# A change to a kernel

A Trainium2 kernel in raw Bass. Each change is traced through the code before it is run; then its result is given, and at the end why.

## The inputs

From the reference program:

~~~python
D_MODEL = 1024
BATCH = 1
SEQ = 512
DEPTH = 2
CHUNK = 64
Q_BLOCK = 128
EPS = 1e-6
NEG = -1e30
FOX_HEADS = 4
FOX_DIM = 64
DIFF_HEADS = 4
DIFF_QK = 64
DIFF_V = 2 * DIFF_QK
MLA_HEADS = 4
MLA_NOPE = 64
MLA_ROPE = 32
MLA_V = 64
MLA_Q_RANK = 256
MLA_KV_RANK = 128
ROPE_THETA = 10000.0
D_FF = 2816
CONV_W = 3
MIX_WIDTH = FOX_HEADS * FOX_DIM + DIFF_HEADS * DIFF_V + MLA_HEADS * MLA_V
IN_SIZES = (FOX_HEADS * FOX_DIM, FOX_HEADS * FOX_DIM, FOX_HEADS * FOX_DIM, FOX_HEADS,
            DIFF_HEADS * 2 * DIFF_QK, DIFF_HEADS * 2 * DIFF_QK, DIFF_HEADS * DIFF_V,
            MLA_Q_RANK, MLA_KV_RANK, MLA_ROPE)
IN_COLS = sum(IN_SIZES)
GRID_W = 64
CTX_LEN = 256
N_MIXERS = 4
F32 = jnp.float32
ML_HEADS = 4
ML_DK = 256
ML_DV = 512
ML_QK = ML_HEADS * ML_DK
ML_INNER = ML_HEADS * ML_DV
ML_CHUNK = 64
ML_SPLITS = (ML_QK, 2 * ML_QK, 2 * ML_QK + ML_INNER, 2 * ML_QK + 2 * ML_INNER, 2 * ML_QK + 3 * ML_INNER)
ML_PROJ = 2 * ML_QK + 3 * ML_INNER + 4 * ML_HEADS
def setup_inputs(seed=0):
    out = dict(first_inputs(seed))
    for name, value in second_inputs(seed + 1).items():
        if name != "x":
            out[name + "_2"] = value
    return out
def setup_inputs(seed=0):
    import zlib
    import numpy as np
    out = dict(_drawn_inputs(seed))
    spreads = {}
    factors = {'diff_norm_g': 3.795,
     'q_norm_g': 8.0,
     'kv_norm_g': 8.0,
     'ln2_g': 2.869,
     'conv_b': 2.844,
     'final_g': 2.731,
     'ada_b_2': 4.021,
     'norm_g_2': 8.0,
     'ml_head_g_2': 8.0,
     'at_q_g_2': 8.0,
     'at_k_g_2': 8.0,
     'at_sink_2': 8.0}
    for name, (base, spread) in spreads.items():
        noise = np.random.default_rng([zlib.crc32(name.encode()), seed]).standard_normal(out[name].shape)
        drawn = base * np.exp(spread * noise) if base else spread * noise
        out[name] = __import__('jax').numpy.asarray(drawn.astype(out[name].dtype))
    for name, factor in factors.items():
        out[name] = (out[name] * factor).astype(out[name].dtype)
    return out
~~~

## The kernel

This version passes the check below. Parts that the changes do not touch are left out, as marked.

~~~python
from contextlib import ExitStack
import math
import numpy as np
import concourse.bass as bass
from concourse import mybir
F32 = mybir.dt.float32
F32R = mybir.dt.float32r
ALU = mybir.AluOpType
ACT = mybir.ActivationFunctionType
AX_X = mybir.AxisListType.X
P = 128
D = 1024
# ... lines 13 to 125 left out
ASB, ATT, ATV, AKR, AKH, AKL, AQS, APT, AZ = 0, 4096, 5504, 7040, 8576, 10112, 11648, 15744, 20864
# ... lines 127 to 175 left out
def program(nc, wts, prm, tab1, tab3, xt, ct, cv, out, known):
# ... lines 177 to 196 left out
    with ExitStack() as ctx:
# ... lines 198 to 346 left out
        apt = arena[:, APT:APT + 5120].rearrange("p (a k h b) -> p a k h b", a=2, k=5, h=4)
# ... lines 348 to 375 left out
        before = {t: (order[i - 1] if i else None) for i, t in enumerate(order)}
# ... lines 377 to 412 left out
        def _(pe):
            sems = {"act": act_done, "dve": dve_done, "pool": pool_done}
            readers = {}
            def claim(banks, *reader):
                for b in banks:
                    if b in readers and readers[b] != reader:
                        pe.wait_ge(sems[readers[b][0]], at(*readers[b]))
                    readers[b] = reader
# ... lines 421 to 494 left out
            def stir(b, n, by=idn):
                if b in readers:
                    reader = readers.pop(b)
                    pe.wait_ge(sems[reader[0]], at(*reader))
                for _ in range(n):
                    nc.tensor.matmul(ps[:, b, 0:128], by, by, start=True, stop=True)
            def norm(tag):
# ... lines 502 to 507 left out
                claim([b], "act", "ln", tag)
                chain(ps[:, b, :w], [(ones[:], scratch(tag)[1][:, :w])], ("norm", tag))
            pe.wait_ge(pool_done, at("pool", "ones"))
            for l in range(DEPTH):
                if l == 0:
                    stir(6, 24, ones[:])
                def h_ready(k):
                    pe.wait_ge(dve_done, at("dve", "hl", ("ln1", l), k))
                for m in range(2):
                    claim([m], "dve", "cn", l, m)
# ... lines 518 to 520 left out
                claim([2], "dve", "cn", l, 2)
                claim([3], "dve", "kr", l)
# ... lines 523 to 527 left out
                def tile_part(x, n, b, k0, kn):
                    (u, _, _, v), = views((x, l, n))
                    if k0 == 0:
                        claim([b], "dve", x + "l", l, n)
                    product(ps[:, b, :], lat(slice(0, 128)), [(u, k0, kn, [r[:, k0:k0 + kn, :] for r in v])],
                            *([(x, l, n), ("used", u)] if k0 + kn == KT else []), start=k0 == 0, stop=k0 + kn == KT)
                def value_tile(j, t, b, k0=0, kn=KT):
                    us = views(("v", l, j))
                    if k0 == 0:
                        claim([b], "act", "v", l, j, t)
# ... lines 538 to 547 left out
                claim([4], "dve", "rsc", l)
# ... lines 549 to 556 left out
                def turn_out(k, b, *blocks):
                    claim([b], "dve", "ot", l, k, blocks[-1] // 3)
# ... lines 559 to 568 left out
                def out_part(part, m, b):
# ... lines 570 to 572 left out
                    claim([b], "dve", *name)
# ... lines 574 to 576 left out
                def fill1(s):
# ... lines 578 to 582 left out
                    if s in MV_STEPS:
# ... lines 584 to 587 left out
                        claim([6], "act", "mv", l, x)
# ... lines 589 to 594 left out
                    if s in MQ_STEPS:
# ... lines 596 to 601 left out
                        claim([b], "dve", "mq", l, r)
                        chain(ps[:, b, :], [(w[:, k, 128 * r:128 * r + 128], cn[:, k, :]) for k in range(2)],
                              ("mq", l, r), *([("used", n)] if r == 3 else []))
                    if s in MK_STEPS:
# ... lines 606 to 608 left out
                        claim([b], "act", "mk", l, h)
# ... lines 610 to 619 left out
                for s in range(nu + 4):
                    if s < nu:
# ... lines 622 to 636 left out
                        claim([s % 3], "dve", "sm", l, s)
# ... lines 638 to 645 left out
                    if u in TASK_NO:
# ... lines 647 to 652 left out
                        claim([3 + tb], *(("act",) if tb else ("dve",)), "pt", l, u)
# ... lines 654 to 658 left out
                    if u in TASK_NO:
# ... lines 660 to 666 left out
                        claim([5], "dve", "o", l, u)
# ... lines 668 to 683 left out
                for j in range(FT):
                    for i in range(2):
                        claim([up_bank(2 * j + i)], "dve", "conv", l, 2 * j + i)
# ... lines 687 to 692 left out
                for j in range(4):
                    b = 2 * (j % 2)
                    for i in range(2):
                        claim([b + i], "dve", "xd", l, 2 * j + i)
# ... lines 697 to 706 left out
            def claim_pair(p, *reader):
                claim([2 * p, 2 * p + 1], *reader)
# ... lines 709 to 712 left out
            for i in range(2):
                claim([2 * i, 2 * i + 1], "act", "mqk", 0, i)
# ... lines 715 to 720 left out
            claim([4, 5], "dve", "glf")
# ... lines 722 to 773 left out
            def values(h):
# ... lines 775 to 778 left out
                for x in range(4):
                    unit(us, x, outs, lambda t: claim([banks[t]], "act", "mv2", h, t))
# ... lines 781 to 851 left out
            def mixed_out(f, j, half, ready=None):
# ... lines 853 to 859 left out
                                     rows(side(i), lambda k, c=c: g_hs[f][:, k - 8 * f, c],
                                          lambda k, c=c: g_ls[:, k - 8 * f, c]), [(nm, f, m)]))
                def claimed(n):
                    m, b = 2 * j + n // 2, 2 * MO_PAIRS[f][(2 * j + n // 2) % 4]
                    claim([b + n % 2], "dve", ("xmc", "xml")[n % 2], f, m)
                if ready is None:
                    unit(us, half, outs, claimed)
                    return
                u, k0, kn, v = us[half]
                for i in range(kn):
                    ready(k0 + i)
                    part = [(u, k0 + i, 1, [r[:, i:i + 1, :] for r in v])]
                    for n, (dst, pairs, names_) in enumerate(outs):
                        end = i == kn - 1
                        product(dst, pairs, part, *(names_ if end else []),
                                *([("used", u)] if end and n == 3 else []), start=False, stop=end)
            for h in range(ML_H):
                if h:
                    project_qk(h, 0)
                    head_norm(h - 1)
                project_qk(h, 1)
                if h == 2:
                    pe.wait_ge(dve_done, at("dve", "gl", 7))
                    for j, half in MO_ORDER[0]:
                        mixed_out(0, j, half)
                values(h)
                scores(h)
                gate_tile(4 * h, 1, 2)
                weight_sums(h)
                gate_tile(4 * h + 1, 1, 2)
                weight_rows(h)
                gate_tile(4 * h + 2, 1, 2)
                gate_tile(4 * h + 3, 0, 3)
                head_rows(h)
            pe.wait_ge(dve_done, at("dve", "gl", 11))
            mixed_out(1, 0, 0)
            head_norm(3)
            mixed_out(1, 1, 0)
            mixed_out(1, 0, 1, lambda k: pe.wait_ge(dve_done, at("dve", "gl", k)))
            for j, half in MO_ORDER[1][3:6]:
                mixed_out(1, j, half)
            def last_mixed(nm, c, x, i, *more):
                us = [views(("mo", 1, 3, n))[0] for n in range(2)]
                b = 2 * MO_PAIRS[1][2 + i] + (nm == "xml")
                if x == 0:
                    claim([b], "dve", nm, 1, 6 + i)
                product(ps[:, b, 0:c.stop - c.start],
                        rows(side(i), lambda k: g_hs[1][:, k - 8, c], lambda k: g_ls[:, k - 8, c]), [us[x]],
                        *([(nm, 1, 6 + i)] if x else []), *([("used", us[x][0])] if i and nm == "xmc" else []),
                        start=x == 0, stop=x == 1)
            for x in range(2):
                for i in range(2):
                    last_mixed("xml", slice(TC, TA), x, i)
            last_mixed("xmc", slice(0, TC), 0, 0)
            last_mixed("xmc", slice(0, TC), 0, 1)
            last_mixed("xmc", slice(0, TC), 1, 0)
            norm(("mL", 1))
            last_mixed("xmc", slice(0, TC), 1, 1)
            stir(0, 8)
            def ha_ready(k):
                pe.wait_ge(dve_done, at("dve", "hl", ("mL", 1), k))
            for t in range(NT):
                claim([t], "act", "aq", 0, t)
            project(("aq", 0), [(ps[:, t, 0:256], lat_toks(t), [("aq", 0, t)]) for t in range(NT)], ha_ready)
            norm(("mC", 1))
            turns = [2, 3, 4, 5, 0, 1]
            for j in range(2):
                def ready_kv(x, j=j):
                    if j == 0 and x == 4:
                        for m in range(KT):
                            pe.wait_ge(dve_done, at("dve", "hl", ("mC", 1), m))
                    claim([4 * (1 - j) + x % 4], "act", "akv", j, turns[x])
                project(("akv", j), [(ps[:, 4 * (1 - j) + x % 4, 0:256], ctx_toks(t) if t < 2 else lat_toks(t - 2),
                                      [("akv", j, t)]) for x, t in enumerate(turns)], claims=ready_kv)
            def turn_keys(g, part, b):
                claim([b], "dve", "ktl", g, part)
                if part == 0:
                    pe.wait_ge(dve_done, at("dve", "kr2"))
                for x in range(2 if part else 4):
                    last = nc.tensor.transpose(ps[:, b, 128 * x:128 * x + 128],
# ... lines 940 to 945 stand in the diff
                for x in range(2):
                    last = nc.tensor.transpose(ps[:, b, 128 * x:128 * x + 128], atq[:, t, 128 * x:128 * x + 128], idn)
                last.then_inc(pe_done, tick("pe", ("qt", g, t)))
            def gate_half(g, i, half, b):
                us = views(("az", g))
                if half == 0:
                    claim([b], "act", "az", 2 * g + i)
                names_ = [("az", 2 * g + i)] if half else []
                names_ += [("used", us[half][0])] if i else []
                product(ps[:, b, :], lat(side(i)), [us[half]], *names_, start=half == 0, stop=half == 1)
            gate_half(0, 0, 0, 6)
            gate_half(0, 0, 1, 6)
            turn_keys(0, 0, 0)
            turn_keys(0, 1, 1)
            for t in range(NT):
                turn_queries(0, t, 2 + t)
            gate_half(0, 1, 0, 7)
            gate_half(0, 1, 1, 7)
            def out_part(m, b, k0, *names_, start, stop):
                (u, first, kn, v), = views(("ao", m // 2, k0 // 4))
                o, n = k0 - first, 4 if k0 == 0 or (start and stop) else 2
                product(ps[:, b, :], lat(side(m % 2)), [(u, k0, n, [r[:, o:o + n, :] for r in v])],
                        *names_, *([("used", u)] if m % 2 and stop else []), start=start, stop=stop)
            def fill(s):
                g, r = divmod(s, 16)
                if g < AT_KV - 1:
                    n = g + 1
                    if r in AQ_STEPS:
                        t, us = AQ_STEPS.index(r), views(("aq", n))
                        claim([7], "act", "aq", n, t)
                        product(ps[:, 7, 0:256], lat_toks(t), us, ("aq", n, t),
                                *([("used", x[0]) for x in us] if t == NT - 1 else []))
                    if r == 5:
                        turn_keys(n, 0, 6)
                    if r == 9:
                        turn_keys(n, 1, 6)
                    if r in AZ_STEPS:
                        i, half = divmod(AZ_STEPS.index(r), 2)
                        gate_half(n, i, half, 7)
                    for t, b in QT_STEPS.get(r, []):
                        turn_queries(n, t, b)
                elif r in AO_STEPS:
                    m = AO_STEPS.index(r)
                    if m == 0:
                        pe.wait_ge(pool_done, at("pool", "aol", 3))
                    claim([7], "dve", "xa0", m)
                    out_part(m, 7, 0, ("xa0", m), start=True, stop=True)
            nu = AT_H * NT
            out_bank = [2, 3, 7, 0, 4, 5, 6, 1]
            def begin_out(m):
                claim([out_bank[m]], "dve", "xa", m)
                out_part(m, out_bank[m], 4, start=True, stop=False)
            for s in range(nu + 5):
                n = s // 4 - 2
                last_read = ("dve", "ag1", n) if s % 4 == 0 and n >= 0 else ("dve", "asm", s)
                if s < nu:
                    g, i, h = s // 16, s // 4 % 4, s % 4
                    ks, ke = max(0, i - 1), min(NT, i + 2)
                    b, nl = 2 * (s % 2), 128 * (ke - ks)
                    if s % 16 == 0:
                        pe.wait_ge(dve_done, at("dve", "ktl", g, 1))
                    if s % 4 == 0:
                        pe.wait_ge(dve_done, at("dve", "qtl", g, i))
                    claim([b, b + 1], *last_read)
                    q = aqs_t[:, g % 2, h // 2, h % 2, 128 * i:128 * i + 128]
                    for dst, first, w in ((ps[:, b, 512 - nl:512], TC + 128 * ks, nl), (ps[:, b + 1, 0:TC], 0, TC)):
                        nc.tensor.matmul(dst, q, akh[:, g % 2, first:first + w], start=True, stop=False)
                        last = nc.tensor.matmul(dst, q, akl[:, g % 2, first:first + w], start=False, stop=True)
                    last.then_inc(pe_done, tick("pe", ("as", s)))
                if s % 4 == 0 and n >= 0:
                    if s >= nu:
                        claim([1], *last_read)
                    pe.wait_ge(dve_done, at("dve", "ad", n))
                    for x in range(2):
                        last = nc.tensor.matmul(ps[:, 1, 256 + 128 * x:384 + 128 * x],
                                                arcb[:, n % 2, 128 * x:128 * x + 128], idn, start=True, stop=True)
# ... lines 1022 to 1027 stand in the diff
                        last = nc.tensor.transpose(ps[:, 4 + j // 4, 128 * (j % 4):128 * (j % 4) + 128],
                                                   asb[:, u % 4, 128 * j:128 * j + 128], idn)
                    last.then_inc(pe_done, tick("pe", ("at", u)))
                if s >= 7 and s % 4 in (3, 0):
                    n = (s - 7) // 4
                    g, i = divmod(n, 4)
                    pairs = [(atv[:, t, 128 * (g // 2):128 * (g // 2) + 128],
                              apt[:, n % 2, k].rearrange("p h b -> p (h b)")) for k, t in enumerate(keys_of(i))]
                    if s % 4 == 3:
                        pe.wait_ge(act_done, at("act", "apt", 4 * n + 3))
                        pe.wait_ge(dve_done, at("dve", "apt", 4 * n + 2))
                        claim([6], "dve", "ag3", n)
                        chain(ps[:, 6, :], pairs[:2], ("apv0", n), stop=False)
                    else:
                        chain(ps[:, 6, :], pairs[2:], ("apv", n), start=False)
                if s < nu:
                    fill(s)
                else:
                    if s == nu:
# ... lines 1047 to 1052 stand in the diff
                    out_part(m, out_bank[m], 6, ("xa", m), start=False, stop=True)
                else:
                    claim([out_bank[m]], "dve", "xa", m)
                    out_part(m, out_bank[m], 4, ("xa", m), start=True, stop=True)
        @block.scalar
        def _(act):
            def split(key, part=slice(None)):
                for u in units_of[key][part]:
                    n, k0, kn, w, sn = units_w[u]
                    act.wait_ge(loaded(u), loads(u))
                    if sn >= SPLIT_SLOTS:
                        act.wait_ge(pe_done, at("pe", "used", unit_of_split[sn - SPLIT_SLOTS]))
                    nc.scalar.activation(wh[:, sn % SPLIT_SLOTS, :kn * w], raw(u)[:, :kn * w],
                                         ACT.Copy).then_inc(act_done, tick("act", ("hi", u)))
            def square(tag, m, key=None, scale=1.0):
                src, nt, w, _ = norms[tag]
                if key:
                    act.wait_ge(dve_done, at("dve", *key, m))
                prev = before[tag]
                if m == 0 and prev:
                    act.wait_ge(pe_done, at("pe", "norm", prev))
                if m in (1, 2) and prev:
                    act.wait_ge(dve_done, at("dve", *last_scaled(prev)))
                if m >= 3:
                    act.wait_ge(pool_done, at("pool", "acc", tag, m - 2))
                sq, acc, _ = scratch(tag)
                dst = acc[:, :w] if m == 0 else sq[:, m % 2, :w]
                nc.scalar.activation(dst, src[:, m, :], ACT.Square, scale=scale).then_inc(
                    act_done, tick("act", ("sq", tag, m)))
            def high(tag, dst, j=0, tiles=None):
                _, nt, w, _ = norms[tag]
                sq = scratch(tag)[0]
                for m in tiles or range(nt):
                    act.wait_ge(dve_done, at("dve", "ht", tag, m))
                    if tag[0] in ("mC", "mL"):
                        nc.scalar.activation(dst[:, m, :], sq[:, m % 2, :w], ACT.Identity,
                                             bias=modv[:, tag[1], m, j:j + 1]).then_inc(
                            act_done, tick("act", ("hh", tag, m)))
                    else:
                        nc.scalar.activation(dst[:, m, :], sq[:, m % 2, :w], ACT.Copy).then_inc(
                            act_done, tick("act", ("hh", tag, m)))
            def root(tag):
                _, nt, w, width = norms[tag]
                act.wait_ge(pe_done, at("pe", "norm", tag))
                if before[tag]:
                    act.wait_ge(dve_done, at("dve", *last_scaled(before[tag])))
                rs = scratch(tag)[2][:, :w]
                nc.scalar.activation(rs, ps[:, norm_bank(tag), :w], ACT.Ln,
                                     bias=col("eps2" if tag == ("mL", 0) else "eps"), scale=1.0 / width).then_inc(
                    act_done, tick("act", ("ln", tag)))
                act.wait_ge(act_done, now("act"))
                nc.scalar.activation(rs, rs, ACT.Exp, scale=-0.5).then_inc(
                    act_done, tick("act", ("rstd", tag)))
            def load_exp_ln():
                nc.scalar.preload_act_table_set("natural_log_exp_and_others")
            def high_x(tag, *tiles):
                for m in tiles:
                    if tag == ("ln1", 0):
                        act.wait_ge(x_loaded[m // 2], 16)
                    elif tag[0] == "ln1":
                        act.wait_ge(dve_done, at("dve", "xd", tag[1] - 1, m))
                    else:
                        act.wait_ge(dve_done, at("dve", "xo", tag[1], 2, m))
                        if m >= 6:
                            act.wait_ge(pe_done, at("pe", "xo", tag[1], 2, KT - 1))
                    nc.scalar.activation(hH[:, m, :], xL[:, m, :], ACT.Identity,
                                         scale=col(tag[0], 8 * tag[1] + m)).then_inc(
                        act_done, tick("act", ("hh", tag, m)))
            def square_x(*tiles):
                for m in tiles:
                    nc.scalar.activation(x_sq[:, m, :], xL[:, m, :], ACT.Square).then_inc(
                        act_done, tick("act", ("sq", ("ln1", 0), m)))
            act.dma_start(prmt[:, 0:HEAD], prm[:, 0:HEAD]).then_inc(prm_loaded, 16)
            load_exp_ln()
            for l in range(DEPTH):
                if l:
                    act.dma_start(arena[:, 0:TAB1], tab1).then_inc(tab1_loaded, 16)
                else:
                    act.wait_ge(prm_loaded, 16)
                    high_x(("ln1", l), 0, 1)
# ... lines 1133 to 1676 left out
            for s in range(nu + 3):
# ... lines 1678 to 1691 left out
                if 0 <= u < nu and u % 2:
# ... lines 1693 to 1696 left out
                    nc.scalar.activation(apt[:, n % 2, 0:k, u % 4, :],
                                         psf[:, 2048:2048 + 128 * k].rearrange("p (k b) -> p k b", k=k),
                                         ACT.Copy).then_inc(act_done, tick("act", ("apt", u)))
# ... lines 1700 to 1705 left out
            for m in range(KT):
                act.wait_ge(dve_done, at("dve", "xa", m))
# ... lines 1708 to 1710 left out
        def _(dve):
# ... lines 1712 to 2327 left out
            for s in range(nu + 5):
# ... lines 2329 to 2351 left out
                if 0 <= u < nu and u % 2 == 0:
# ... lines 2353 to 2356 left out
                    V.tensor_copy(apt[:, n % 2, 0:k, u % 4, :],
                                  psf[:, 2048:2048 + 128 * k].rearrange("p (k b) -> p k b", k=k)).then_inc(
                        dve_done, tick("dve", ("apt", u)))
# ... lines 2360 to 2378 left out
            for m in range(KT):
                dve.wait_ge(pe_done, at("pe", "xa", m))
                V.scalar_tensor_tensor(out=xL[:, m, :], in0=ps[:, [2, 3, 7, 0, 4, 5, 6, 1][m], :],
                                       scalar=modv[:, 1, 16 + m, 0:1], in1=xL[:, m, :], op0=ALU.mult,
                                       op1=ALU.add).then_inc(dve_done, tick("dve", ("xa", m)))
# ... lines 2384 to 2691 left out
~~~

## The check

Each version is built for the chip and then run in the instruction-level simulator with its race detector on. The run must end, and the outputs must be finite and agree with the reference within bounds. A version can fail by a data race, a semaphore race, a deadlock, NaN or inf, wrong values, a read of memory that it has not written, or a refusal by the build. The simulator fills memory that was never written with NaN and refuses most reads of bytes that still belong to an earlier tile. The race detector takes semaphore waits and drains, with what follows from them, as order. Queue order serves between TensorE's matmuls and transposes, except in the row-tile case below; on another engine it does not order a compute instruction's write after an earlier compute instruction's read, whatever the distance. It also counts as data races, when nothing orders them, two engines on one PSUM bank and 32-partition quadrant, reads included; two matmuls from different row tiles of one tiling mode into one bank and quadrant; and two Pool instructions in which different Q7 cores both read or both write the same 16 partitions, the cores being counted from each operand's start partition. A wait on an engine's compute instruction covers its earlier compute instructions. Most reads of SBUF or PSUM bytes last written under another tensor's name are refused, padding included.

## Change 1, to the kernel above

~~~diff
--- before.py
+++ after.py
@@ -940,6 +940,8 @@
                                                akr[:, 4 * part + x, 128 * (g // 2):128 * (g // 2) + 128], idn)
                 last.then_inc(pe_done, tick("pe", ("kt", g, part)))
             def turn_queries(g, t, b):
+                if t == 0 and g:
+                    stir(b, 18)
                 claim([b], "dve", "qtl", g, t)
                 if t == 0:
                     pe.wait_ge(dve_done, at("dve", "qr", g))
@@ -1022,6 +1024,8 @@
                     last.then_inc(pe_done, tick("pe", ("ar", n)))
                 u = s - 3
                 if 0 <= u < nu:
+                    if s % 16 in (14, 15):
+                        stir(4, 9)
                     pe.wait_ge(act_done, at("act", "aexp", u))
                     claim([4, 5], *(("act",) if u % 2 else ("dve",)), "apt", u)
                     for j in range(len(keys_of(u // 4 % 4))):
@@ -1047,6 +1051,7 @@
                         pe.wait_ge(pool_done, at("pool", "aol", 5))
                     for m in {nu: [0], nu + 1: [1, 2], nu + 2: [3], nu + 3: [4, 5]}.get(s, []):
                         begin_out(m)
+            stir(out_bank[6], 20)
             pe.wait_ge(dve_done, at("dve", "aol", 6, 15))
             for m in range(KT):
                 if m < 6:
~~~

### Trace

1. Hunks in order.
 - `turn_queries`: for `t == 0 and g`, adds `stir(b, 18)` before `claim([b], "dve", "qtl", g, t)`. It touches bank b, columns 0:128, and the `readers` entry of b.
 - Attention loop, `0 <= u < nu`: for `s % 16 in (14, 15)`, adds `stir(4, 9)` before the `aexp` wait and `claim([4, 5], ...)`. It touches bank 4, columns 0:128.
 - After the loop: adds `stir(out_bank[6], 20)` before the wait on `("aol", 6, 15)`.

2. The helper: `if b in readers: reader = readers.pop(b); pe.wait_ge(...)`, then n matmuls `ps[:, b, 0:128], by, by, start=True, stop=True`. It has no `then_inc` and no `tick`, so no PE count moves. Operands are `idn`, 128 columns, output 512 bytes per partition inside one bank. `stir(0, 8)` already runs with default `idn` later than its creation, so the operand is written and legal. The `start=True` clears has_written over the whole bank on all four quadrants, by the Trainium skill's PSUM page, so an open accumulation group in any touched bank would be damaged.

3. Does popping the entry drop a guard? After the pop, the following `claim` finds no entry for b, emits no wait and records the new reader. The popped reader was waited on by `stir` itself, before its first matmul. Between stir and the transposes nobody else reads b. The guard moves earlier and is not lost.

4. First hunk, trips. The calls before the loop are `turn_queries(0, t, 2 + t)`, g = 0, so no stir. Inside `fill`, n = 1, 2, 3 each give one stir, at t = 0. Banks come from `QT_STEPS`, which is left out. Could b hold an open group, such as the bank 6 pair `apv0`/`apv` or the bank 7 gate halves? The existing claim already waits for the recorded reader at this very place, and the transposes then write columns 0:256 of b. For bank 6 with `apv0` open, that claim would wait for `ag3` n, which needs the later `apv`; the passing version would hang. For bank 7 between gate halves, it would wait for an `az` needing half 1. So b has no such pending reader here. The stir waits on the same reader, and its columns 0:128 lie inside those the transposes overwrite.

5. Could the stir wait where the old claim did not? Claim skips only if the entry equals `("dve","qtl",g,0)`. That name is claimed once per g, so the old entry always differs. The wait was already present; it only precedes the `qr` wait, with just the dummy matmuls between. No new cycle.

6. Second hunk. With `g = s // 16`, first trips are s = 14 (u = 11) and s = 15 (u = 12). At s = 14 the entry of bank 4 is `("dve","apt",10)`, since 10 is even; at s = 15 it is `("act","apt",11)`. The readers take `psf[:, 2048:2048 + 128 * k]`, starting at bank 4 and running into bank 5 when k = 5. Stir waits for that reader, writes bank 4, then claim waits again through bank 5's untouched entry. The reader before it, on the other engine, was waited on by the previous claim. No bank collision remains.

7. Does swapping the order of the `aexp` and `apt` waits create a deadlock? Between them stand only dummy matmuls, which signal nothing; both waits were required before the same transposes. Apt 10 needs transposes of u = 10, issued at s = 13, and buffer `apt[:, 0]`, whose previous user's `apv` 0 was issued at s = 8. All are behind the wait. The last trips, s = 62 and 63, have u = 59 and 60, before `begin_out` takes banks 4 and 5 at nu + 3. The first transpose, j = 0, overwrites exactly columns 0:128 of bank 4, so no dummy value reaches `apt`.

8. Third hunk. `out_bank = [2, 3, 7, 0, 4, 5, 6, 1]`, index 6 is bank 6. Would an output already begun be wiped? `begin_out` is called for m = 0 to 5: banks 2, 3, 7, 0, 4, 5. Bank 6 is not among them. Its last chain pair is n = 15: `apv0` at s = 67, `apv` at s = 68, the loop's last trip. The entry is `("dve","ag3",15)`; stir waits for it, and everything PE must supply (`ar` 15, `apv` 15) is already issued. Afterwards m = 6 claims bank 6 and uses `start=True`, overwriting columns 0:512.

9. Row tiles and PE order: all matmuls and transposes around use 128 contraction rows, one row tile. Matmuls complete in program order by the skill's TensorE page, so stir followed by real writes is ordered.

10. Forecast: no fault is found. The riskiest access is `stir(4, 9)` against the two-engine `apt` readers, closed by the pop and `pe.wait_ge(sems[reader[0]], at(*reader))`; next is bank 6 after the loop, closed by the `ag3` wait and the list of begun outputs. The residue lies in the unseen `QT_STEPS`. The change should act as clock warming only and pass.

Verdict before the run: it passes the check (chance of passing: 95 in 100).

### Result

The version passed the check. It also gave the right result on a Trainium2 chip.

## Why change 1 passed

A near version deadlocked:

~~~text
DeadlockException: Deadlock detected!
simulate(): machine quiescent with 44 timeline(s) still parked — deadlock:
  core 0 I-13539: parked on SemWait { wait: SyncWait { sync_type: semaphore, id: 102, ant_name: Some("dve_done"), wait_mode: sem_ge_imm, wait_value: Some(1809), wait_reg: None }, receive_overhead_ns: 29 }
  core 0 I-18427: parked on SemWait { wait: SyncWait { sync_type: semaphore, id: 100, ant_name: Some("pe_done"), wait_mode: sem_ge_imm, wait_value: Some(958), wait_reg: None }, receive_overhead_ns: 8 }
[cut]
~~~

From that version to this one:

~~~diff
--- before.py
+++ after.py
@@ -941,8 +941,8 @@
                 last.then_inc(pe_done, tick("pe", ("kt", g, part)))
             def turn_queries(g, t, b):
+                if t == 0 and g:
+                    stir(b, 18)
                 claim([b], "dve", "qtl", g, t)
                 if t == 0:
-                    if g:
-                        stir(b, 18)
                     pe.wait_ge(dve_done, at("dve", "qr", g))
                 for x in range(2):
@@ -1025,8 +1025,8 @@
                 u = s - 3
                 if 0 <= u < nu:
-                    claim([4, 5], *(("act",) if u % 2 else ("dve",)), "apt", u)
                     if s % 16 in (14, 15):
                         stir(4, 9)
                     pe.wait_ge(act_done, at("act", "aexp", u))
+                    claim([4, 5], *(("act",) if u % 2 else ("dve",)), "apt", u)
                     for j in range(len(keys_of(u // 4 % 4))):
                         last = nc.tensor.transpose(ps[:, 4 + j // 4, 128 * (j % 4):128 * (j % 4) + 128],
@@ -1052,5 +1052,4 @@
                     for m in {nu: [0], nu + 1: [1, 2], nu + 2: [3], nu + 3: [4, 5]}.get(s, []):
                         begin_out(m)
-            claim([out_bank[6]], "dve", "xa", 6)
             stir(out_bank[6], 20)
             pe.wait_ge(dve_done, at("dve", "aol", 6, 15))
~~~

The easiest place to break is the pairing of `stir` with `claim`. `stir` runs `reader = readers.pop(b)` and waits for that reader, while `claim` ends with `readers[b] = reader`, the reader of what PE is about to write. With `stir` first, as in this version, the popped entry is an older reader whose PE input is already issued. At s = 14, `stir(4, 9)` waits for `("dve", "apt", 10)`, fed by the transposes at s = 13. After the loop it waits for `("dve", "ag3", 15)`, whose `apv` was issued at s = 68. The later `claim` then needs no wait on that bank.

The near version claimed first in all three places. Its `stir` popped the new reader: `qtl` of g and t 0, `apt` of the same u, or `xa` 6. PE waited for a copy of a result that it issues only after the wait, and the reader waited for PE. The message shows parked waits on `dve_done` at 1809 and on `pe_done` at 958. It names no lines. The `dve_done` wait is likely the `qtl` one in `turn_queries`, because at s = 14 the `apt` wait would be on `act_done` (u = 11). The rule comes from the code.

The trace in hindsight. The forecast was right. Steps 3, 5 and 7 decided it: `stir` pops and waits for the old reader, and both waits stood before the same writes already. Step 8 closed bank 6. Recounted: u = 11 and 12 at s = 14 and 15, `apv0` 15 at s = 67, `apv` 15 at s = 68, six banks begun. Steps 4 and 5 rested on `QT_STEPS`, which is left out; step 4 got round it by arguing from the existing claim, and the pass settles that doubt for the check. The chip result was also right. The clock warming named in step 10 is not shown by any run. The trace did not state the reverse order, claim then stir, as the hazard.

To carry over. Where a helper pops and waits for a bank's recorded reader, check that it is called before the claim that records the next reader; after it, PE waits for a reader of work it has not issued.
